# A change to a kernel

A Trainium2 kernel in Tile for eight cores. Each change is traced through the code before it is run; then its result is given, and at the end why.

## The inputs

From the reference program:

~~~python
D_MODEL = 1024
BATCH = 1
SEQ = 2048
DEPTH = 1
DEC_BATCH = 1
DEC_SEQ = 2048
PAST_LEN = 128
HEAD_DIM = 64
N_HEADS = 8
N_KV_HEADS = 2
Q_PER_KV = N_HEADS // N_KV_HEADS
ATTN_WIDTH = N_HEADS * HEAD_DIM
KV_WIDTH = N_KV_HEADS * HEAD_DIM
N_FGROUPS = 8
FGROUP_DIM = 64
F_WIDTH = N_FGROUPS * FGROUP_DIM
MIX_WIDTH = ATTN_WIDTH + F_WIDTH
IN_WIDTH = ATTN_WIDTH + 2 * KV_WIDTH + ATTN_WIDTH + F_WIDTH + F_WIDTH
PLE_DIM = 256
GRID_W = 64
Q_BLOCK = 128
ROPE_THETA = 10000.0
EPS = 1e-6
kernel_name = "hybrid_gqa_fnet_encoder"
_drawn_inputs = setup_float32
def setup_float32(seed: int = 0) -> dict:
    key = jax.random.key(0)
    ks = jax.random.split(key, 16)
    f32 = jnp.float32
    nrm = lambda k, shape, s: jax.random.normal(k, shape, f32) * s
    return {
        "x_prompt": nrm(ks[0], (BATCH, SEQ, D_MODEL), 1.0),
        "x_sample": nrm(ks[1], (DEC_BATCH, DEC_SEQ, D_MODEL), 1.0),
        "p_prompt": nrm(ks[2], (DEPTH, BATCH, SEQ, PLE_DIM), 1.0),
        "p_sample": nrm(ks[3], (DEPTH, DEC_BATCH, DEC_SEQ, PLE_DIM), 1.0),
        "g_norm": 1.0 + nrm(ks[4], (DEPTH, D_MODEL), 0.02),
        "w_in": nrm(ks[5], (DEPTH, D_MODEL, IN_WIDTH), D_MODEL ** -0.5),
        "g_q": 1.0 + nrm(ks[6], (DEPTH, HEAD_DIM), 0.02),
        "g_k": 1.0 + nrm(ks[7], (DEPTH, HEAD_DIM), 0.02),
        "w_fmix": nrm(ks[8], (DEPTH, N_FGROUPS, FGROUP_DIM, FGROUP_DIM), FGROUP_DIM ** -0.5),
        "w_out": nrm(ks[9], (DEPTH, MIX_WIDTH, D_MODEL), MIX_WIDTH ** -0.5),
        "g_ple": 1.0 + nrm(ks[10], (DEPTH, D_MODEL), 0.02),
        "w_ple_gate": nrm(ks[11], (DEPTH, D_MODEL, D_MODEL), D_MODEL ** -0.5),
        "w_ple": nrm(ks[12], (DEPTH, PLE_DIM, D_MODEL), PLE_DIM ** -0.5),
        "g_final": 1.0 + nrm(ks[13], (D_MODEL,), 0.02),
    }
def setup_float32(seed=0):
    import zlib
    import numpy as np
    out = dict(_drawn_inputs(seed))
    spreads = {}
    factors = {'g_norm': 7.738,
     'g_q': 8.0,
     'g_k': 8.0,
     'g_ple': 64.0,
     'g_final': 7.503,
     'p_prompt': 2.987,
     'p_sample': 2.979,
     'w_ple_gate': 4.461,
     'w_ple': 2.982}
    for name, (base, spread) in spreads.items():
        noise = np.random.default_rng([zlib.crc32(name.encode()), seed]).standard_normal(out[name].shape)
        drawn = base * np.exp(spread * noise) if base else spread * noise
        out[name] = __import__('jax').numpy.asarray(drawn.astype(out[name].dtype))
    for name, factor in factors.items():
        out[name] = (out[name] * factor).astype(out[name].dtype)
    return out
def setup_inputs():
    return {k: jnp.asarray(v).astype(jnp.bfloat16) for k, v in setup_float32(0).items()}
~~~

## The kernel

This version passes the check below.

~~~python
import numpy as np
import concourse.bass as bass
import concourse.tile as tile
from concourse import mybir
from concourse.libnrt import (
    TRN2_NUM_CORES_PER_NODE,
    PhysicalAddress,
    get_dma_mask_from_physical,
    logical_to_physical_core_id,
)
F16 = mybir.dt.float16
F32 = mybir.dt.float32
BF16 = mybir.dt.bfloat16
ALU = mybir.AluOpType
ACTF = mybir.ActivationFunctionType
AX = mybir.AxisListType
GROUP = [list(range(8))]
N, D, EPS = 2048, 1024, 1e-6
def input_shard_spec():
    return {}
def _tables():
    rows = N // 64
    inv = 10000.0 ** (-np.arange(16, dtype=np.float64) / 16)
    row = np.repeat(np.arange(rows), 64)[:, None] * inv[None]
    col = np.tile(np.arange(64), rows)[:, None] * inv[None]
    ang = np.concatenate([row, row, col, col], -1)
    cos, sin = np.cos(ang), np.sin(ang)
    sgn = np.where((np.arange(64) // 16) % 2 == 0, -1.0, 1.0)
    sin = sin * sgn
    rope = np.zeros((8, 128, 2, 2, 64), np.float16)
    i = np.arange(128)
    for j in range(8):
        for ab, tok in enumerate((128 * j + i, 1920 - 128 * j + i)):
            rope[j, :, ab, 0] = cos[tok]
            rope[j, :, ab, 1] = sin[tok]
    cs = np.zeros((8, 128, 8, 2, 129), np.float16)
    cx = np.zeros((8, 8, 2, 129), np.float16)
    sc = 1.0 / np.sqrt(N)
    for j in range(8):
        k = 128 * j + np.arange(129)
        for r in range(8):
            n = 128 * r + i
            th = 2 * np.pi * ((n[:, None] * k[None]) % N) / N
            cs[j, :, r, 0] = np.cos(th) * sc
            cs[j, :, r, 1] = np.sin(th) * sc
            th = 2 * np.pi * (((1920 - 128 * r) * k) % N) / N
            cx[j, r, 0] = np.cos(th) * sc
            cx[j, r, 1] = np.sin(th) * sc
    ch = np.zeros((64, 3, 4, 128), np.float16)
    nq = np.zeros((64, 8, 8), np.float16)
    cp = np.arange(64)
    for s in range(4):
        for c in range(32):
            a = 2 * np.pi * ((c * cp) % 64) / 64
            ch[:, 0, s, 32 * s + c] = np.cos(a) / 16
            ch[:, 1, s, 32 * s + c] = np.sin(a) / 16
            ch[:, 2, s, 32 * s + c] = -np.sin(a) / 16
    for g in range(8):
        nq[:, g, g] = np.where(cp % 2 == 0, 1.0, -1.0) / 16
    return rope, cs, cx, ch, nq, np.eye(128, dtype=np.float16)
def _senders():
    node = TRN2_NUM_CORES_PER_NODE
    plans = []
    for parity in (0, 1):
        phys = [logical_to_physical_core_id(lg, parity, trn_type="TRN2") for lg in range(node)]
        plans.append({ps: (lg % 8, phys[lg - lg % 8], get_dma_mask_from_physical(ps, phys[lg - lg % 8])) for lg, ps in enumerate(phys)})
    return plans
def kernel(tc, ins, outs):
    nc = tc.nc
    rope_d, cs_d, cx_d, ch_d, nq_d, id_d = [nc.inline_tensor(t, name=f"tbl{i}") for i, t in enumerate(_tables())]
    xs = [ins["x_prompt"], ins["x_sample"]]
    ps = [ins["p_prompt"], ins["p_sample"]]
    w_in = ins["w_in"][0].rearrange("(a p) c -> p a c", p=128)
    j = nc.sync.partition_id()
    offs = [j * 128, j * (-128) + 1920]
    from contextlib import ExitStack
    es = ExitStack()
    with es:
        P = es.enter_context(tc.tile_pool(name="persist", bufs=1))
        DR = es.enter_context(tc.tile_pool(name="dr", bufs=1, space=bass.MemoryType.DRAM))
        PS = es.enter_context(tc.tile_pool(name="ps", bufs=1, space=bass.MemoryType.PSUM))
        WK = es.enter_context(tc.tile_pool(name="wk", bufs=2))
        S1 = es.enter_context(tc.tile_pool(name="s1", bufs=1))
        W1 = es.enter_context(tc.tile_pool(name="w1", bufs=2))
        def misc(shape, dt=F32):
            return PS.tile(shape, dt, tag="m", bufs=1, name="m")
        def big(shape, dt=F32):
            return PS.tile(shape, dt, tag="S", bufs=3, name="S")
        us = S1.tile([128, 4, 1024], F16, tag="a1", name="us")
        ueo = S1.tile([128, 2, 8, 2, 128], F16, tag="a2", name="ueo")
        ue, uo = ueo[:, 0], ueo[:, 1]
        wf = S1.tile([128, 8, 512], BF16, tag="b1", name="wf")
        wfc = S1.tile([128, 8, 520], F16, tag="b2", name="wfc")
        wkv = S1.tile([128, 8, 256], BF16, tag="c", name="wkv")
        wq = S1.tile([128, 8, 512], BF16, tag="q", name="wq")
        uT = S1.tile([128, 8, 512], F16, tag="u", name="uT")
        wga = S1.tile([128, 8, 512], BF16, tag="ga", name="wga")
        wgf = S1.tile([128, 8, 512], BF16, tag="gf", name="wgf")
        ident = P.tile([128, 128], F16, name="ident")
        nc.scalar.dma_start(out=ident[:], in_=id_d[:, :])
        gn = P.tile([128, 8], BF16, name="gn")
        wfm = P.tile([64, 8, 64], BF16, name="wfm")
        cht = S1.tile([64, 3, 4, 128], F16, tag="d", name="cht")
        nqt = P.tile([64, 8, 8], F16, name="nqt")
        nc.scalar.dma_start(out=gn[:], in_=ins["g_norm"][0].rearrange("(a p) -> p a", p=128))
        xr = P.tile([128, 4, 1024], BF16, name="xr")
        for s in range(2):
            for ab in range(2):
                nc.sync.dma_start(out=xr[:, s * 2 + ab], in_=xs[s][0, bass.ds(offs[ab], 128), :])
        nc.sync.dma_start(out=wkv[:], in_=w_in[:, :, 512:768])
        rope = S1.tile([128, 2, 2, 64], F16, name="rope")
        nc.sync.dma_start(out=rope[:], in_=rope_d[bass.ds(j, 1)].rearrange("o p a b c -> (o p) a b c"))
        gqk = P.tile([128, 2, 64], BF16, name="gqk")
        nc.gpsimd.dma_start(out=gqk[:, 0], in_=ins["g_q"][0].partition_broadcast(128))
        nc.gpsimd.dma_start(out=gqk[:, 1], in_=ins["g_k"][0].partition_broadcast(128))
        nc.sync.dma_start(out=wf[:], in_=w_in[:, :, 1280:1792])
        nc.sync.dma_start(out=wq[:], in_=w_in[:, :, 0:512])
        pT = P.tile([128, 2, 512], BF16, name="pT")
        for s in range(2):
            for ab in range(2):
                b = s * 2 + ab
                nc.sync.dma_start_transpose(out=pT[:, :, b * 128:(b + 1) * 128], in_=ps[s][0, 0, bass.ds(offs[ab], 128), :])
        nc.sync.dma_start(out=wga[:], in_=w_in[:, :, 768:1280])
        gple = P.tile([128, 8], BF16, name="gple")
        cst = P.tile([128, 8, 2, 129], F16, name="cst")
        cxt = P.tile([8, 2, 129], F16, name="cxt")
        mhalf = P.tile([128, 16], F32, name="mhalf")
        nc.gpsimd.memset(mhalf[:], -0.5)
        mone = P.tile([128, 16], F32, name="mone")
        nc.gpsimd.memset(mone[:], -1.0)
        kvs = S1.tile([128, 2, 516], F16, name="kvs")
        kva = [P.tile([128, 8, 516], F16, name=f"kva{s}") for s in range(2)]
        ksw = [P.tile([128, 8, 256], F16, name=f"ksw{s}") for s in range(2)]
        gs = S1.tile([128, 2, 520], F16, name="gs")
        gall = [P.tile([128, 8, 520], F16, tag=f"gall{s}", name=f"gall{s}") for s in range(2)]
        vview = kvs[:, :, 256:516].rearrange("p s (b k c) -> p s b k c", b=2, k=2)
        for s in range(2):
            nc.gpsimd.memset(vview[:, s, :, :, 64:65], 2.0)
        wv = wf[:].rearrange("p a (g c) -> p a g c", g=8)
        cosv = wfc[:, :, 0:256].rearrange("p a (g c) -> p a g c", g=8)
        sinv = wfc[:, :, 264:520].rearrange("p a (g c) -> p a g c", g=8)
        nc.gpsimd.memset(sinv[:, :, :, 0:1], 0.0)
        nc.gpsimd.dma_start(out=wfm[:], in_=ins["w_fmix"][0].rearrange("g c d -> c g d"))
        nc.gpsimd.dma_start(out=nqt[:], in_=nq_d[:, :, :])
        ones = S1.tile([128, 512], BF16, name="ones")
        nc.vector.memset(ones[:], 0.0)
        gn32 = P.tile([128, 8], F32, name="gn32")
        nc.vector.tensor_copy(out=gn32[:], in_=gn[:])
        warm = P.tile([128, 8], F32, name="warm")
        nc.scalar.activation(out=warm[:], in_=mhalf[:, 0:8], func=ACTF.Exp)
        qz = P.tile([128, 8, 512], F16, name="qz")
        region = tc.manual_schedule(engines={mybir.EngineType.PE, mybir.EngineType.DVE, mybir.EngineType.Activation, mybir.EngineType.Pool, mybir.EngineType.SP})
        region.__enter__()
        wup = misc([128, 512])
        for _ in range(24):
            nc.tensor.matmul(wup[:], lhsT=ones[:, 0:128], rhs=ones[:], start=True, stop=True)
        ssx = P.tile([128, 4], F32, name="ssx")
        m4 = P.tile([128, 4], F32, name="m4")
        r4 = P.tile([128, 4], F32, name="r4")
        jx = S1.tile([128, 1024], BF16, tag="d", name="jx")
        def square(b, eng):
            if eng is nc.scalar:
                nc.scalar.activation(out=jx[:], in_=xr[:, b], func=ACTF.Square, accum_out=ssx[:, b:b + 1])
            else:
                nc.vector.scalar_tensor_tensor(out=us[:, b], in0=xr[:, b], scalar=1.0, in1=xr[:, b], op0=ALU.mult, op1=ALU.mult, accum_out=ssx[:, b:b + 1])
        def rnorm(s):
            c = slice(2 * s, 2 * s + 2)
            nc.vector.tensor_scalar(out=m4[:, c], in0=ssx[:, c], scalar1=1.0 / D, scalar2=EPS, op0=ALU.mult, op1=ALU.add)
            nc.gpsimd.tensor_tensor(out=r4[:, c], in0=m4[:, c], in1=mhalf[:, 0:2], op=ALU.pow)
        def scale(s):
            for b in (2 * s, 2 * s + 1):
                nc.vector.tensor_scalar(out=us[:, b], in0=xr[:, b], scalar1=r4[:, b:b + 1], scalar2=None, op0=ALU.mult)
        pxs = {}
        def trans(s):
            px = big([128, 8, 2, 128], F16)
            for ab in range(2):
                for a in range(8):
                    nc.tensor.transpose(px[:, a, ab], us[:, 2 * s + ab, a * 128:(a + 1) * 128], ident[:])
            pxs[s] = px
        def evac(s):
            px = pxs[s]
            for a in range(8):
                o, i = uT[:, a, s * 256:(s + 1) * 256], px[:, a].rearrange("p b t -> p (b t)")
                if a >= 4:
                    nc.scalar.activation(out=o, in_=i, func=ACTF.Copy, scale=gn32[:, a:a + 1])
                else:
                    nc.vector.tensor_scalar(out=o, in0=i, scalar1=gn32[:, a:a + 1], scalar2=None, op0=ALU.mult)
        tab = S1.tile([128, 2, 2, 2, 64], F16, name="tab")
        v = lambda a: a.rearrange("p (k h c) -> p k h c", k=2, h=2)
        def tabs(t):
            for ab in range(2):
                nc.vector.tensor_tensor(out=tab[:, t, ab, 0], in0=rope[:, ab, 0], in1=gqk[:, t], op=ALU.mult)
                nc.vector.tensor_tensor(out=v(tab[:, t, ab, 1]), in0=v(rope[:, ab, 1]), in1=v(gqk[:, t])[:, :, ::-1], op=ALU.mult)
        pks = {}
        def kvmm(s):
            pk = big([128, 2, 256])
            for ab in range(2):
                for a in range(8):
                    nc.tensor.matmul(pk[:, ab], lhsT=uT[:, a, s * 256 + ab * 128:s * 256 + ab * 128 + 128], rhs=wkv[:, a], start=a == 0, stop=a == 7)
            pks[s] = pk
        rot = lambda a: a.rearrange("p n (k h c) -> p n k h c", k=2, h=2)[:, :, :, ::-1]
        kst = {}
        def kcopy(s):
            kr = W1.tile([128, 4, 64], F16, tag="kr", name="kr")
            nc.scalar.copy(out=kr[:].rearrange("p (b h) c -> p b (h c)", b=2), in_=pks[s][:, :, 0:128])
            nc.scalar.copy(out=vview[:, s, :, :, 0:64], in_=pks[s][:, :, 128:256].rearrange("p b (h c) -> p b h c", h=2))
            kst[s] = kr
        def knorm(s):
            kr = kst[s]
            sq = W1.tile([128, 4, 64], BF16, tag="ksq", bufs=1, name="ksq")
            nc.vector.tensor_tensor(out=sq[:], in0=kr[:], in1=kr[:], op=ALU.mult)
            ss = W1.tile([128, 4], F32, tag="kss", name="kss")
            nc.vector.tensor_reduce(out=ss[:], in_=sq[:], axis=AX.X, op=ALU.add)
            nc.vector.tensor_scalar(out=ss[:], in0=ss[:], scalar1=1.0 / 64, scalar2=EPS, op0=ALU.mult, op1=ALU.add)
            rs = W1.tile([128, 4], F32, tag="krs", name="krs")
            nc.gpsimd.tensor_tensor(out=rs[:], in0=ss[:], in1=mhalf[:, 0:4], op=ALU.pow)
            kst[s] = kr, rs
        def krope(s):
            kr, rs = kst[s]
            kt1 = W1.tile([128, 4, 64], F16, tag="kt1", name="kt1")
            kt2 = W1.tile([128, 4, 64], F16, tag="kt2", bufs=1, name="kt2")
            for ab in range(2):
                bs = slice(ab * 2, ab * 2 + 2)
                nc.vector.tensor_tensor(out=kt1[:, bs], in0=kr[:, bs], in1=tab[:, 1, ab, 0].unsqueeze(1).to_broadcast([128, 2, 64]), op=ALU.mult)
                nc.vector.tensor_tensor(out=rot(kt2[:, bs])[:, :, :, ::-1], in0=rot(kr[:, bs]), in1=v(tab[:, 1, ab, 1]).unsqueeze(1).to_broadcast([128, 2, 2, 2, 16]), op=ALU.mult)
            nc.vector.tensor_tensor(out=kt1[:], in0=kt1[:], in1=kt2[:], op=ALU.add)
            kst[s] = kt1, rs
        def kmul(s):
            kt1, rs = kst[s]
            kn = W1.tile([128, 4, 64], F16, tag="kn", name="kn")
            nc.vector.tensor_tensor(out=kn[:], in0=kt1[:], in1=rs[:].unsqueeze(2).to_broadcast([128, 4, 64]), op=ALU.mult)
            kst[s] = kn
        def ktr(s):
            kn = kst[s]
            pt = misc([128, 2, 128], F16)
            for b in range(2):
                nc.tensor.transpose(pt[:, b], kn[:, b * 2:b * 2 + 2].rearrange("p h c -> p (h c)"), ident[:])
            nc.vector.tensor_copy(out=kvs[:, s, 0:256].rearrange("p (b t) -> p b t", b=2), in_=pt[:])
        def fold_w(aa, e):
            for a in aa:
                e.tensor_tensor(out=cosv[:, a, :, 1:32], in0=wv[:, a, :, 1:32], in1=wv[:, a, :, 63:32:-1], op=ALU.add)
                e.tensor_tensor(out=sinv[:, a, :, 1:32], in0=wv[:, a, :, 1:32], in1=wv[:, a, :, 63:32:-1], op=ALU.subtract)
        def fold_u(s):
            A = uT[:, :, s * 256:s * 256 + 128]
            B = uT[:, :, s * 256 + 128:s * 256 + 256]
            nc.vector.tensor_tensor(out=ue[:, :, s, 1:128], in0=A[:, :, 1:128], in1=B[:, :, 127:0:-1], op=ALU.add)
            nc.vector.tensor_tensor(out=uo[:, :, s, 1:128], in0=A[:, :, 1:128], in1=B[:, :, 127:0:-1], op=ALU.subtract)
            nc.vector.tensor_copy(out=ue[:, :, s, 0:1], in_=A[:, :, 0:1])
            nc.vector.tensor_copy(out=uo[:, :, s, 0:1], in_=A[:, :, 0:1])
        def gmm(s):
            pg = big([128, 2, 512])
            for t, (u_, lo, n_) in enumerate(((ue, 0, 264), (uo, 264, 256))):
                for a in range(8):
                    nc.tensor.matmul(pg[:, t, 0:n_], lhsT=u_[:, a, s], rhs=wfc[:, a, lo:lo + n_], start=a == 0, stop=a == 7)
            for t, (lo, n_) in enumerate(((0, 264), (264, 256))):
                nc.scalar.copy(out=gs[:, s, lo:lo + n_], in_=pg[:, t, 0:n_])
        gx = S1.tile([2, 520], F16, name="gx")
        def gxmm():
            px = big([2, 2, 512])
            for t, (lo, n_) in enumerate(((0, 264), (264, 256))):
                for a in range(8):
                    nc.tensor.matmul(px[:, t, 0:n_], lhsT=uT[:, a, 128::256], rhs=wfc[:, a, lo:lo + n_], start=a == 0, stop=a == 7)
            for t, (lo, n_) in enumerate(((0, 264), (264, 256))):
                c = nc.scalar.copy(out=gx[:, lo:lo + n_], in_=px[:, t, 0:n_])
            return c
        def q(b, pq):
            for a in range(8):
                nc.tensor.matmul(pq[:], lhsT=uT[:, a, b * 128:(b + 1) * 128], rhs=wq[:, a], start=a == 0, stop=a == 7)
                if a % 2:
                    yield 526
            yield "E"
            qr = W1.tile([128, 8, 64], F16, tag="qr", name="qr")
            qsq = W1.tile([128, 8, 64], F32, tag="qsq", bufs=1, name="qsq")
            nc.scalar.copy(out=qr[:], in_=pq[:].rearrange("p (h c) -> p h c", h=8))
            yield "E"
            nc.scalar.activation(out=qsq[:], in_=qr[:], func=ACTF.Square)
            yield "E"
            qss = W1.tile([128, 8], F32, tag="qss", name="qss")
            nc.vector.tensor_reduce(out=qss[:], in_=qsq[:], axis=AX.X, op=ALU.add)
            nc.vector.tensor_scalar(out=qss[:], in0=qss[:], scalar1=64 * EPS, scalar2=None, op0=ALU.add)
            qrs = W1.tile([128, 8], F32, tag="qrs", name="qrs")
            nc.gpsimd.tensor_tensor(out=qrs[:], in0=qss[:], in1=mhalf[:, 0:8], op=ALU.pow)
            qt1 = W1.tile([128, 8, 64], F16, tag="qt1", bufs=1, name="qt1")
            qt2 = W1.tile([128, 8, 64], F16, tag="qt2", bufs=1, name="qt2")
            nc.vector.tensor_tensor(out=qt1[:], in0=qr[:], in1=tab[:, 0, b % 2, 0].unsqueeze(1).to_broadcast([128, 8, 64]), op=ALU.mult)
            nc.vector.tensor_tensor(out=rot(qt2[:])[:, :, :, ::-1], in0=rot(qr[:]), in1=v(tab[:, 0, b % 2, 1]).unsqueeze(1).to_broadcast([128, 8, 2, 2, 16]), op=ALU.mult)
            nc.vector.tensor_tensor(out=qt1[:], in0=qt1[:], in1=qt2[:], op=ALU.add)
            yield "E"
            qn = W1.tile([128, 4, 2, 64], F16, tag="qn", bufs=1, name="qn")
            for kv in range(2):
                nc.vector.tensor_tensor(out=qn[:, :, kv], in0=qt1[:, kv * 4:kv * 4 + 4], in1=qrs[:, kv * 4:kv * 4 + 4].unsqueeze(2).to_broadcast([128, 4, 64]), op=ALU.mult)
            yield (1,)
            pt = misc([128, 8, 128], F16)
            for h in range(8):
                for d in range(2):
                    nc.tensor.transpose(pt[d * 64:d * 64 + 64, h], qn[:, h % 4, h // 4], ident[:])
            yield "E"
            nc.vector.tensor_copy(out=qz[:, :, b * 128:(b + 1) * 128], in_=pt[:])
        wc = P.tile([128, 3, 4, 128], F16, name="wc")
        wn = P.tile([8, 4, 128], F16, name="wn")
        mixT = P.tile([128, 8, 512], F16, name="mixT")
        def fprep():
            for t in range(3):
                yield
                pw = misc([128, 8, 64])
                for g in range(8):
                    nc.tensor.matmul(pw[:, g], lhsT=cht[:, t, g % 4], rhs=wfm[:, g], start=True, stop=True)
                nc.scalar.copy(out=wc[:, t], in_=pw[:].rearrange("p (a g) c -> p a (g c)", a=4))
            yield
            pw = misc([8, 8, 64])
            for g in range(8):
                nc.tensor.matmul(pw[:, g], lhsT=nqt[:, g], rhs=wfm[:, g], start=True, stop=True)
            nc.scalar.copy(out=wn[:], in_=pw[:].rearrange("p (a g) c -> p a (g c)", a=4))
        def run(gen):
            for _ in gen:
                pass
        square(0, nc.scalar)
        square(1, nc.vector)
        rnorm(0)
        square(2, nc.scalar)
        square(3, nc.vector)
        rnorm(1)
        scale(0)
        trans(0)
        tabs(1)
        scale(1)
        evac(0)
        trans(1)
        kvmm(0)
        tabs(0)
        evac(1)
        kvmm(1)
        kcopy(0)
        kcopy(1)
        fold_w((5, 6, 7), nc.gpsimd)
        fold_w((0, 1), nc.vector)
        nc.vector.tensor_copy(out=cosv[:, :, :, 0], in_=wv[:, :, :, 0])
        nc.vector.tensor_copy(out=wfc[:, :, 256:264], in_=wv[:, :, :, 32])
        knorm(0)
        krope(0)
        knorm(1)
        kmul(0)
        q0 = q(0, big([128, 512]))
        for _ in range(6):
            next(q0)
        ktr(0)
        krope(1)
        kmul(1)
        ktr(1)
        gxd = DR.tile([8, 2, 520], F16, name="gxd")
        nc.sync.dma_start(out=cht[:], in_=ch_d[:, :, :, :])
        nc.sync.dma_start(out=cst[:], in_=cs_d[bass.ds(j, 1)].rearrange("o p r t k -> (o p) r t k"))
        nc.sync.dma_start(out=cxt[:], in_=cx_d[bass.ds(j, 1)].rearrange("o r t k -> (o r) t k"))
        with tc.collective(replica_groups=GROUP, shared_outs=[kva[0][:], kva[1][:], gall[0][:], gall[1][:], gxd[:]], sems=5) as cc:
            incs = []
            def bc(i, dst, src, pat):
                incs.append(cc.remote_dma_broadcast_einops(dst[:], src, remote_sem=cc.sems[i], repeat=pat))
            bc(0, kva[0], kvs[:, 0], "R p f -> S p R f")
            bc(1, kva[1], kvs[:, 1], "R p f -> S p R f")
            fold_w((4,), nc.gpsimd)
            fold_w((2, 3), nc.vector)
            gxmm()
            bc(2, gxd, gx[:], "R p f -> S R p f")
            fold_u(0)
            fold_u(1)
            q1 = q(1, big([128, 512]))
            for _ in range(6):
                next(q1)
            fp = fprep()
            next(fp)
            gmm(0)
            next(fp)
            bc(3, gall[0], gs[:, 0], "R p f -> S p R f")
            gmm(1)
            next(fp)
            bc(4, gall[1], gs[:, 1], "R p f -> S p R f")
            run(q0)
            run(fp)
            for i, dst in enumerate((kva[0], kva[1], gxd, gall[0], gall[1])):
                cc.wait_inc(cc.sems[i], incs[i], acquire=[dst[:]])
        gxa = P.tile([8, 2, 520], F16, name="gxa")
        for g in range(2):
            nc.sync.dma_start(out=ksw[0][64 * g:64 * g + 64], in_=kva[0][64 - 64 * g:128 - 64 * g, :, 0:256])
        loads = [
            lambda: nc.sync.dma_start(out=wgf[:, 0:4], in_=w_in[:, 0:4, 1792:2304]),
            lambda: nc.sync.dma_start(out=wgf[:, 4:8], in_=w_in[:, 4:8, 1792:2304]),
            lambda: nc.sync.dma_start(out=gxa[:], in_=gxd[:]),
            lambda: nc.sync.dma_start(out=ksw[1][0:64], in_=kva[1][64:128, :, 0:256]),
            lambda: nc.sync.dma_start(out=ksw[1][64:128], in_=kva[1][0:64, :, 0:256]),
            lambda: nc.sync.dma_start(out=gple[:], in_=ins["g_ple"][0].rearrange("(a p) -> p a", p=128)),
        ]
        gas = P.tile([128, 4, 512], F16, name="gas")
        gfs = P.tile([128, 4, 512], F16, name="gfs")
        def silu2(pp, dst):
            th = WK.tile([128, 512], F16, tag="th", name="th")
            raw = WK.tile([128, 512], F16, tag="raw", name="raw")
            yield "E"
            nc.scalar.copy(out=raw[:], in_=pp[:])
            yield "E"
            nc.scalar.activation(out=th[:], in_=raw[:], func=ACTF.Tanh, scale=0.5)
            nc.gpsimd.tensor_tensor(out=th[:], in0=th[:], in1=raw[:], op=ALU.mult)
            nc.gpsimd.tensor_tensor(out=dst, in0=th[:], in1=raw[:], op=ALU.add)
        def ga(b):
            pp = (big if late[0] else misc)([128, 512])
            for a in range(8):
                nc.tensor.matmul(pp[:], lhsT=uT[:, a, b * 128:(b + 1) * 128], rhs=wga[:, a], start=a == 0, stop=a == 7)
                if a % 2:
                    yield 526
            yield from silu2(pp, gas[:, b])
        def gf(g):
            pp = (big if late[0] else misc)([128, 512])
            for a in range(8):
                nc.tensor.matmul(pp[:], lhsT=wgf[:, a, g * 128:(g + 1) * 128], rhs=uT[:, a], start=a == 0, stop=a == 7)
                if a % 2:
                    yield 526
            yield from silu2(pp, gfs[:, g])
        def dft(s):
            ut = WK.tile([128, 5, 129], F16, tag="ut", name="ut")
            for ms in (((0, 0, 128, 0), (1, 128, 128, 0), (2, 256, 8, 0)), ((3, 264, 128, 1), (4, 392, 128, 1))):
                pu = (big if late[0] else misc)([128, 3, 129])
                for m, lo, n_, cs_ in ms:
                    o = pu[0:n_, m % 3]
                    for r in range(8):
                        nc.tensor.matmul(o, lhsT=gall[s][:, r, lo:lo + n_], rhs=cst[:, r, cs_], start=r == 0, stop=False)
                    nc.tensor.matmul(o, lhsT=gxa[:, s, lo:lo + n_], rhs=cxt[:, cs_], start=False, stop=True)
                    yield 650
                yield "E"
                m0 = ms[0][0]
                nc.scalar.copy(out=ut[:, m0:m0 + 2], in_=pu[:, m0 % 3:m0 % 3 + 2])
                if m0 == 0:
                    nc.scalar.copy(out=ut[0:8, 2], in_=pu[0:8, 2])
                yield (2,)
            for g2 in range(2):
                pm = (big if late[0] else misc)([128, 2, 256])
                for gi in range(2):
                    g = g2 * 2 + gi
                    for ab in range(2):
                        kk = slice(0, 128) if ab == 0 else slice(128, 0, -1)
                        o = pm[:, gi, ab * 128:(ab + 1) * 128]
                        nc.tensor.matmul(o, lhsT=wc[:, 0, g], rhs=ut[:, g // 2, kk], start=True, stop=False)
                        nc.tensor.matmul(o, lhsT=wc[:, 2 - ab, g], rhs=ut[:, 3 + g // 2, kk], start=False, stop=False)
                        nc.tensor.matmul(o, lhsT=wn[:, g], rhs=ut[0:8, 2, kk], start=False, stop=True)
                    yield 450
                yield "E"
                g = 4 + g2 * 2
                nc.vector.tensor_tensor(out=mixT[:, g:g + 2, s * 256:(s + 1) * 256], in0=pm[:], in1=gfs[:, g2 * 2:g2 * 2 + 2, s * 256:(s + 1) * 256], op=ALU.mult)
                yield (2,)
        late = [False]
        thin = [False]
        negm = P.tile([128, 4, 8, 2], F32, name="negm")
        heads = [0, 4, 1, 5, 2, 6, 3, 7]
        groups = [heads[0:2], heads[2:3], heads[3:5], heads[5:6], heads[6:8]]
        ats = {}
        def combine(b, gi, O):
            grp = groups[gi]
            nh = len(grp)
            i0 = heads.index(grp[0])
            at = ats[b]
            Ob = WK.tile([128, nh, 2, 65], F32, tag=f"Ob{nh}", name="Ob")
            nc.scalar.copy(out=Ob[:], in_=O)
            w = WK.tile([128, nh, 4], F32, tag=f"w{nh}", name="w")
            nc.scalar.activation(out=w[:, :, 1], in_=wd[:, b, i0:i0 + nh], func=ACTF.Exp)
            nc.gpsimd.tensor_tensor(out=Ob[:, :, 0], in0=Ob[:, :, 0], in1=w[:, :, 1:2].to_broadcast([128, nh, 65]), op=ALU.mult)
            nc.gpsimd.tensor_tensor(out=Ob[:, :, 0], in0=Ob[:, :, 0], in1=Ob[:, :, 1], op=ALU.add)
            nc.gpsimd.tensor_tensor(out=w[:, :, 2], in0=Ob[:, :, 0, 64], in1=mone[:, 0:nh], op=ALU.pow)
            nc.gpsimd.tensor_tensor(out=Ob[:, :, 1, 0:64], in0=Ob[:, :, 0, 0:64], in1=w[:, :, 2:3].to_broadcast([128, nh, 64]), op=ALU.mult)
            for hi, h in enumerate(grp):
                nc.gpsimd.tensor_tensor(out=at[:, h * 64:(h + 1) * 64], in0=Ob[:, hi, 1, 0:64], in1=gas[:, b, h * 64:(h + 1) * 64], op=ALU.mult)
        def mixt(b):
            pt = (big if late[0] else misc)([128, 4, 128], F16)
            for i in range(4):
                nc.tensor.transpose(pt[:, i], ats[b][:, i * 128:(i + 1) * 128], ident[:])
            yield "E"
            nc.vector.tensor_copy(out=mixT[:, 0:4, b * 128:(b + 1) * 128], in_=pt[:])
        wd = P.tile([128, 4, 8], F32, name="wd")
        Oall = PS.tile([128, 3, 2, 65], F32, tag="O", bufs=1, name="O")
        units = [(b, gi, hi, h, hf) for b in range(4) for gi, grp in enumerate(groups) for hi, h in enumerate(grp) for hf in range(2)]
        Os = {}
        prts = {}
        pend = []
        LAG, EARLY = 7, 5
        F2 = {}
        Ss = {}
        def qk(u):
            b, gi, hi, h, hf = units[u]
            s, kv = b // 2, h // 4
            S = big([128, 1024])
            for c in (0, 1) * (2 if thin[0] else 1):
                r0 = hf * 4 + c * 2
                half = (kv + c) % 2 if u >= EARLY else kv
                rows = slice(half * 64, half * 64 + 64)
                src = (kva if half == kv else ksw)[s]
                nc.tensor.matmul(S[:, c * 512:(c + 1) * 512].rearrange("p (r t) -> p r t", r=2), lhsT=qz[rows, h, b * 128:(b + 1) * 128], rhs=src[rows, r0:r0 + 2, 0:256], start=True, stop=True)
            Ss[u] = S
        def mx(u):
            b, gi, hi, h, hf = units[u]
            i = heads.index(h)
            S = Ss[u]
            nm = negm[:, b, i, hf:hf + 1]
            nc.vector.tensor_reduce(out=nm, in_=S[:], axis=AX.X, op=ALU.max, negate=True)
            if hf == 1:
                nc.vector.tensor_tensor(out=nm, in0=nm, in1=negm[:, b, i, 0:1], op=ALU.min)
                nc.gpsimd.tensor_tensor(out=wd[:, b, i:i + 1], in0=nm, in1=negm[:, b, i, 0:1], op=ALU.subtract)
            Ss[u] = S, nm
        def ex(u):
            S, nm = Ss.pop(u)
            pr = WK.tile([128, 1024], F16, tag="pr", bufs=4, name="pr")
            nc.scalar.activation(out=pr[:], in_=S[:], func=ACTF.Exp, bias=nm, scale=1.0)
            prT = WK.tile([128, 8, 128], F16, tag="prT", bufs=5, name="prT")
            nc.sync.dma_start_transpose(out=prT[:], in_=pr[:])
            prts[u] = prT
        def pv(u):
            b, gi, hi, h, hf = units[u]
            s, kv = b // 2, h // 4
            nh = len(groups[gi])
            if hi == 0 and hf == 0:
                if gi == 0:
                    ats[b] = WK.tile([128, 512], F16, tag="at", name="at")
                Os[b, gi] = Oall[:, 0:2] if nh == 2 else Oall[:, 2:3]
            O = Os[b, gi]
            prT = prts.pop(u)
            for t in range(8):
                r, t2 = hf * 4 + t // 2, t % 2
                v0 = 256 + t2 * 130 + kv * 65
                nc.tensor.matmul(O[:, hi, hf], lhsT=prT[:, t], rhs=kva[s][:, r, v0:v0 + 65], start=t == 0, stop=t == 7)
            if hi == nh - 1 and hf == 1:
                combine(b, gi, O)
                if gi == len(groups) - 1:
                    pend.append((u + LAG + 4, mixt(b)))
        w_o = ins["w_out"][0].rearrange("(a p) c -> p a c", p=128)
        w_g = ins["w_ple_gate"][0].rearrange("(a p) c -> p a c", p=128)
        def get(n, shape, dt, tag):
            F2[n] = S1.tile(shape, dt, tag=tag, name=n)
            return F2[n]
        get("wo0", [128, 4, 1024], BF16, "a1")
        get("wo1", [128, 4, 1024], BF16, "a2")
        get("wg0", [128, 4, 1024], BF16, "b1")
        get("wg1", [128, 4, 1024], BF16, "b2")
        get("wple", [128, 2, 1024], BF16, "c")
        get("gfin", [128, 1024], BF16, "d")
        F2["wo"] = [F2[f"wo{a // 4}"][:, a % 4] for a in range(8)]
        F2["wg"] = [F2[f"wg{a // 4}"][:, a % 4] for a in range(8)]
        for n_, src in (("wo", w_o), ("wg", w_g)):
            for a in range(0, 8, 2):
                loads.append(lambda n_=n_, src=src, a=a: nc.sync.dma_start(out=F2[f"{n_}{a // 4}"][:, a % 4:a % 4 + 2], in_=src[:, a:a + 2]))
            if n_ == "wo":
                loads.append(lambda: nc.sync.dma_start(out=F2["wple"][:], in_=ins["w_ple"][0].rearrange("(a p) c -> p a c", p=128)))
        loads.append(lambda: nc.sync.dma_start(out=F2["gfin"][:], in_=ins["g_final"][:].partition_broadcast(128)))
        def open2():
            get("pl", [128, 4, 1024], F16, "q")
            get("yb", [128, 4, 1024], BF16, "u")
            get("hy", [128, 4, 1024], F16, "ga")
            get("tj", [128, 4, 1024], F16, "gf")
            return
            yield
        def open3():
            F2["h"] = P.tile([128, 4, 1024], F16, tag="gall0", name="h4")
            return
            yield
        halves = [slice(0, 512), slice(512, 1024)]
        def ple(b):
            for hs in halves:
                pp = (big if late[0] else misc)([128, 512])
                for a in range(2):
                    nc.tensor.matmul(pp[:], lhsT=pT[:, a, b * 128:(b + 1) * 128], rhs=F2["wple"][:, a, hs], start=a == 0, stop=a == 1)
                nc.scalar.activation(out=F2["pl"][:, b, hs], in_=pp[:], func=ACTF.Copy, scale=0.5)
                yield 526
        def rstd(ss, c, tag):
            v_ = WK.tile([128, 1], F32, tag=tag + "v", name="rv")
            nc.gpsimd.tensor_scalar(out=v_[:], in0=ss[:], scalar1=c * 4096.0 / D, scalar2=c * EPS, op0=ALU.mult, op1=ALU.add)
            r_ = WK.tile([128, 1], F32, tag=tag + "r", name="rr")
            nc.gpsimd.tensor_tensor(out=r_[:], in0=v_[:], in1=mhalf[:, 0:1], op=ALU.pow)
            return r_
        hts, r1s, r2s, ys, hTs = {}, {}, {}, {}, {}
        def half_psum(late):
            return [None, None]
        def outp(b, late):
            wo = F2["wo"]
            tk = slice(b * 128, (b + 1) * 128)
            h = F2["h"][:, b]
            ss = WK.tile([128, 1], F32, tag="hss", name="hss")
            phs = half_psum(late)
            for i, hs in enumerate(halves):
                o = (big if late else misc)([128, 512])[:]
                for n_, a in enumerate((4, 5, 6, 7, 0, 1, 2, 3)):
                    nc.tensor.matmul(o, lhsT=mixT[:, a, tk], rhs=wo[a][:, hs], start=a == 4, stop=a == 3)
                    if n_ % 2:
                        yield 526
                nc.vector.tensor_tensor(out=h[:, hs], in0=o, in1=xr[:, b, hs], op=ALU.add)
            jk = F2["tj"][:, 2 + b % 2]
            nc.scalar.activation(out=jk, in_=h, func=ACTF.Square, scale=1.0 / 64, accum_out=ss[:])
            r1s[b] = rstd(ss, 4.0, "a")
            hts[b] = h
        def trh(b):
            h = hts[b]
            hT = F2["hy"][:, b % 2].rearrange("p (a t) -> p a t", a=8)
            pt = big([128, 8, 128], F16)
            for i in range(8):
                nc.tensor.transpose(pt[:, i], h[:, i * 128:(i + 1) * 128], ident[:])
            for i4 in range(2):
                nc.vector.tensor_tensor(out=hT[:, i4 * 4:i4 * 4 + 4], in0=pt[:, i4 * 4:i4 * 4 + 4], in1=gple[:, i4 * 4:i4 * 4 + 4].unsqueeze(2).to_broadcast([128, 4, 128]), op=ALU.mult)
            hTs[b] = hT
        def gate(b, late):
            wg, pl = F2["wg"], F2["pl"]
            h, hT = hts[b], hTs[b]
            y = F2["hy"][:, 2 + b % 2]
            th = F2["tj"][:, b % 2]
            phs = half_psum(late)
            for q_, hs in enumerate(halves):
                o = (big if late else misc)([128, 512])[:]
                for a in range(8):
                    nc.tensor.matmul(o, lhsT=hT[:, a], rhs=wg[a][:, hs], start=a == 0, stop=a == 7)
                    if a % 2:
                        yield 526
                nc.scalar.activation(out=th[:, hs], in_=o, func=ACTF.Tanh, scale=r1s[b][:])
                nc.vector.scalar_tensor_tensor(out=y[:, hs], in0=th[:, hs], scalar=1.0, in1=pl[:, b, hs], op0=ALU.add, op1=ALU.mult)
                nc.vector.tensor_tensor(out=y[:, hs], in0=y[:, hs], in1=h[:, hs], op=ALU.add)
            jk = F2["tj"][:, 2 + b % 2]
            ss2 = WK.tile([128, 1], F32, tag="yss", name="yss")
            nc.scalar.activation(out=jk, in_=y, func=ACTF.Square, scale=1.0 / 64, accum_out=ss2[:])
            r2s[b] = rstd(ss2, 1.0, "b")
            ys[b] = y
        def ybo(b):
            for hs in (halves if b == 3 else [slice(0, 1024)]):
                nc.vector.scalar_tensor_tensor(out=F2["yb"][:, b, hs], in0=ys[b][:, hs], scalar=r2s[b][:], in1=F2["gfin"][:, hs], op0=ALU.mult, op1=ALU.mult)
        DONE = object()
        queue = [ga(0), ga(1), ("q", 2), ga(2), ("q", 3), ga(3)] + [gf(g) for g in range(4)] + [open2(), dft(0), dft(1), open3()] + [ple(b) for b in range(4)]
        pend.append((1, q1))
        cur, credit, hold = None, 0, 0
        post = []
        for u in range(64 + LAG):
            if u < 64:
                qk(u)
            if u >= LAG:
                pv(u - LAG)
            if u == 63:
                late[0] = True
            if u == 64:
                queue.append(outp(0, True))
            credit = min(credit, 0) + (2100 if u < 4 else 1052)
            used = False
            npost = []
            while credit > 0 and (u >= hold or late[0]):
                if cur is None:
                    due = [p for p in pend if p[0] <= u]
                    if due:
                        pend.remove(due[0])
                        cur = due[0][1]
                    elif queue:
                        cur = queue.pop(0)
                        if isinstance(cur, tuple):
                            cur = q(cur[1], misc([128, 512]))
                    else:
                        break
                c = next(cur, DONE)
                if c is DONE:
                    cur = None
                elif isinstance(c, tuple):
                    pend.append((u + c[0], cur))
                    cur = None
                elif c == "E":
                    npost.append(cur)
                    cur = None
                    hold = u + 2
                    used = True
                    if not late[0]:
                        break
                else:
                    used = True
                    credit -= c
            thin[0] = u < 64 and not used
            if u < 64:
                mx(u)
            if 1 <= u <= 64:
                ex(u - 1)
                if u >= 2 and u % 2 == 0 and loads:
                    loads.pop(0)()
            todo, post = post + npost, []
            for g_ in todo:
                c = next(g_, DONE)
                if c == "E":
                    post.append(g_)
                elif isinstance(c, tuple):
                    pend.append((u + c[0], g_))
                elif c is not DONE:
                    pend.append((u + 1, g_))
        print("left", len(queue), len(loads), [p[0] for p in pend], len(post))
        for g_ in post + ([cur] if cur else []) + [p[1] for p in pend if p[1] not in post] + queue:
            run(g_)
        recv = DR.tile([4, 8, 128, 1024], BF16, name="recv")
        plans = _senders()
        node = TRN2_NUM_CORES_PER_NODE
        alike = plans[0] == plans[1]
        yb = F2["yb"]
        jj = nc.sync.partition_id()
        with tc.collective(replica_groups=GROUP, shared_outs=[recv[:]], sems=5) as cc:
            def send(b):
                cuts = halves if b == 3 else [slice(0, 1024)]
                for arm in tc.SwitchCoreId([mybir.EngineType.Pool], n=node if alike else 4 * node):
                    pl_ = plans[arm.node_id_4 & 1]
                    rank, dst, mask = pl_[arm.pa.phys]
                    if rank == 0 and b == 0:
                        cc.wait_entry_barrier(synchronizes=[recv[:]])
                    for i, hs in enumerate(cuts):
                        if rank == 0:
                            total = sum(bin(m_).count("1") for r_, d_, m_ in pl_.values() if d_ == arm.pa.phys and r_ != 0)
                            cc.wait_inc(cc.sems[b + i], total, acquire=[recv[b, :, :, hs]])
                        else:
                            pa = PhysicalAddress.from_phys(dst)
                            cc.remote_dma(recv[b, rank, :, hs], yb[:, b, hs], remote_sem=cc.sems[b + i], pid=pa.pnc, routing_id=pa.rid, dma_engine_mask=mask)
                s, ab = b // 2, b % 2
                r0 = 0 if ab == 0 else 1920
                nc.sync.dma_start(out=outs[s][0, r0:r0 + 128, :], in_=yb[:, b])
                with tc.If(jj == 0):
                    for hs in cuts:
                        for r in range(1, 8):
                            r0 = 128 * r if ab == 0 else 1920 - 128 * r
                            nc.sync.dma_start(out=outs[s][0, r0:r0 + 128, hs], in_=recv[b, r, :, hs])
            run(outp(1, True))
            trh(0)
            run(gate(0, True))
            run(outp(2, True))
            trh(1)
            ybo(0)
            send(0)
            run(gate(1, True))
            run(outp(3, True))
            trh(2)
            ybo(1)
            send(1)
            run(gate(2, True))
            trh(3)
            ybo(2)
            send(2)
            run(gate(3, True))
            ybo(3)
            send(3)
        region.__exit__(None, None, None)
~~~

## The check

Each version is built for the chip and then run in the instruction-level simulator with its race detector on. The run must end, and the outputs must be finite and agree with the reference within bounds. A version can fail by a data race, a semaphore race, a deadlock, NaN or inf, wrong values, a read of memory that it has not written, or a refusal by the build. The simulator fills memory that was never written with NaN and refuses most reads of bytes that still belong to an earlier tile. Tile gives a tile its slot at its first write; tiles of one tag take their slots in the order in which the code first writes them, while other ready work may be reordered; a deadlock over slots is found when the kernel is built.

## Change 1, to the kernel above

~~~diff
--- before.py
+++ after.py
@@ -300,17 +300,14 @@
         wn = P.tile([8, 4, 128], F16, name="wn")
         mixT = P.tile([128, 8, 512], F16, name="mixT")
         def fprep():
-            for t in range(3):
-                yield
+            for t in range(4):
+                n_ = 128 if t < 3 else 8
                 pw = misc([128, 8, 64])
                 for g in range(8):
-                    nc.tensor.matmul(pw[:, g], lhsT=cht[:, t, g % 4], rhs=wfm[:, g], start=True, stop=True)
-                nc.scalar.copy(out=wc[:, t], in_=pw[:].rearrange("p (a g) c -> p a (g c)", a=4))
-            yield
-            pw = misc([8, 8, 64])
-            for g in range(8):
-                nc.tensor.matmul(pw[:, g], lhsT=nqt[:, g], rhs=wfm[:, g], start=True, stop=True)
-            nc.scalar.copy(out=wn[:], in_=pw[:].rearrange("p (a g) c -> p a (g c)", a=4))
+                    nc.tensor.matmul(pw[0:n_, g], lhsT=cht[:, t, g % 4] if t < 3 else nqt[:, g], rhs=wfm[:, g], start=True, stop=True)
+                yield "E"
+                nc.scalar.copy(out=wc[:, t] if t < 3 else wn[:], in_=pw[0:n_].rearrange("p (a g) c -> p a (g c)", a=4))
+                yield (1,)
         def run(gen):
             for _ in gen:
                 pass
@@ -333,7 +330,7 @@
         kcopy(0)
         kcopy(1)
         fold_w((5, 6, 7), nc.gpsimd)
-        fold_w((0, 1), nc.vector)
+        fold_w((0, 1, 2, 3), nc.vector)
         nc.vector.tensor_copy(out=cosv[:, :, :, 0], in_=wv[:, :, :, 0])
         nc.vector.tensor_copy(out=wfc[:, :, 256:264], in_=wv[:, :, :, 32])
         knorm(0)
@@ -357,25 +354,26 @@
                 incs.append(cc.remote_dma_broadcast_einops(dst[:], src, remote_sem=cc.sems[i], repeat=pat))
             bc(0, kva[0], kvs[:, 0], "R p f -> S p R f")
             bc(1, kva[1], kvs[:, 1], "R p f -> S p R f")
-            fold_w((4,), nc.gpsimd)
-            fold_w((2, 3), nc.vector)
+            fold_w((4,), nc.vector)
+            next(q0)
             gxmm()
             bc(2, gxd, gx[:], "R p f -> S R p f")
             fold_u(0)
+            next(q0)
             fold_u(1)
+            next(q0)
+            gmm(0)
+            bc(3, gall[0], gs[:, 0], "R p f -> S p R f")
+            next(q0)
+            gmm(1)
+            bc(4, gall[1], gs[:, 1], "R p f -> S p R f")
+            run(q0)
             q1 = q(1, big([128, 512]))
             for _ in range(6):
                 next(q1)
             fp = fprep()
             next(fp)
-            gmm(0)
             next(fp)
-            bc(3, gall[0], gs[:, 0], "R p f -> S p R f")
-            gmm(1)
-            next(fp)
-            bc(4, gall[1], gs[:, 1], "R p f -> S p R f")
-            run(q0)
-            run(fp)
             for i, dst in enumerate((kva[0], kva[1], gxd, gall[0], gall[1])):
                 cc.wait_inc(cc.sems[i], incs[i], acquire=[dst[:]])
         gxa = P.tile([8, 2, 520], F16, name="gxa")
@@ -624,7 +622,7 @@
             for hs in (halves if b == 3 else [slice(0, 1024)]):
                 nc.vector.scalar_tensor_tensor(out=F2["yb"][:, b, hs], in0=ys[b][:, hs], scalar=r2s[b][:], in1=F2["gfin"][:, hs], op0=ALU.mult, op1=ALU.mult)
         DONE = object()
-        queue = [ga(0), ga(1), ("q", 2), ga(2), ("q", 3), ga(3)] + [gf(g) for g in range(4)] + [open2(), dft(0), dft(1), open3()] + [ple(b) for b in range(4)]
+        queue = [fp, ga(0), ga(1), ("q", 2), ga(2), ("q", 3), ga(3)] + [gf(g) for g in range(4)] + [open2(), dft(0), dft(1), open3()] + [ple(b) for b in range(4)]
         pend.append((1, q1))
         cur, credit, hold = None, 0, 0
         post = []
~~~

### Trace

1. The hunks in order.
 - `fprep`: four trips of one loop, full-height `misc` tile (tag "m", one bank, one slot), rows 0:8 used for `t == 3`; yields become `"E"` after the matmuls and `(1,)` after the copy. Touches `wc`, `wn`, `cht`, `nqt`, `wfm`.
 - `fold_w((0, 1), nc.vector)` takes slices 0 to 3; writes `wfc`.
 - In the collective: slice 4 moves to `nc.vector`; the steps of `q0` are spread between `gxmm`, `fold_u`, `gmm`; `q1` starts after `gmm(1)`; `fp` is stepped only twice and `run(fp)` goes.
 - `queue` gains `fp` at its head, in front of `ga(0)`.

2. Is every slice of `wfc` folded before `gxmm`? Slices 5, 6, 7 go to `nc.gpsimd`, 0 to 3 and then 4 to `nc.vector`, making eight. Columns 0 and 256:264 are copied for all slices, and `sinv[..., 0:1]` is memset. The `tensor_tensor` reads two bf16 SBUF operands and writes F16, legal on VectorE. All precede `gxmm` in code order. Closed.

3. The steps of `q0`. Before the collective six `next` calls run: four 526 yields, the `"E"`, then the copy into `qr` and another `"E"`. The four new calls do the Square; the statistics and rope; the `qn` products; and the transposes into `misc`. `run(q0)` then copies into `qz[:, :, 0:128]`. That is before `qk(0)` reads it. `qsq`, `qt1`, `qt2`, `qn` have one buffer each, and `q1` first writes `qsq` after `q0` has ended, so their order is sound.

4. PSUM. `big` has three slots of two banks (six), "m" one bank, and `Oall` is 3*2*65*4 = 1560 bytes, one bank: eight in all. The `big` order is now `q0`, `gxmm`, `gmm(0)`, `gmm(1)`, `q1`; each tile has its evacuating copies in code before a fourth tile wants its slot (`q0`'s `qr` copy before `gmm(1)`, for one). No cycle is seen.

5. `fprep` shapes. `pw` is `[128, 8, 64]` F32, 2048 bytes, one bank. For `t == 3`, `nqt[:, g]` is `[64, 8]`, so output `pw[0:8, g]` has 8 rows, matching `wn` `[8, 4, 128]`. Each matmul is start and stop at once, so no partial sum is lost. The two `next(fp)` calls do `t = 0` matmuls and the copy into `wc[:, 0]`. Three trips remain for the queue.

6. Where does the main loop reach them? The rules: an `"E"` from `cur` sets `hold = u + 2` and breaks, and `todo = post + npost` steps the generator once more in the same trip. `pend` starts as `[(1, q1)]`.
 - u=0: `q1` is not due, so `queue.pop(0)` is `fp`. `t = 1` matmuls, `"E"`, `hold = 2`; at the trip's end the copy to `wc[:, 1]`, `(1,)`, so `pend` is `[(1, q1), (1, fp)]`.
 - u=1: `u >= hold` is false; nothing.
 - u=2: `q1` is first due: Square, `"E"`, `hold = 4`; trip's end: statistics and rope, `"E"`, into `post`.
 - u=3: held; `q1` makes `qn` and yields `(1,)`, `pend` `[(1, fp), (4, q1)]`.
 - u=4: `fp`, `t = 2`, `hold = 6`, copy, `pend` `[(4, q1), (5, fp)]`.
 - u=6: `q1` transposes, `hold = 8`, then the copy into `qz[:, :, 128:256]`; it ends. `qk(16)` needs this at u=16, so that read is served.
 - u=8: `fp`, `t = 3`, `hold = 10`, copy to `wn`, `pend` `[(9, fp)]`.
 - u=9: held.
 - u=10: `fp` returns `DONE`; only now does `ga(0)` leave the queue.

7. Who needs `ga(0)`? `combine` reads `gas[:, b, h * 64:(h + 1) * 64]`. `groups[0]` is heads 0 and 4, so units 0 to 3 of b=0; `hi == nh - 1 and hf == 1` holds at unit 3. With `LAG` 7, `pv(3)` runs at u=10. In the loop body `pv(u - LAG)` stands before the `while credit > 0` block, so `combine(0, 0, O)` is issued in trip 10 ahead of even the first matmul of `ga(0)`.

8. Could `gas[:, 0]` be written elsewhere first? `gas` comes from the persist pool with `name="gas"`, and its only writer is the last line of `silu2`, `out=dst`, called from `ga(b)`. No memset covers it. From u=10 the credit of 1052 pays two 526 yields, u=11 the other two, and at u=12 comes the `"E"`, with the raw copy at that trip's end and the Tanh and final add at u=13. `combine(0, 1)` for unit 5 comes at u=12 and is early too. Tracking follows code order, so the later write waits for the read and not the reverse. A semaphore cannot mend this.

9. Comparison with the earlier queue: `ga(0)` was popped at u=0, spent 4*526 = 2104 of the 2100 credit, gave its `"E"` at u=1 and wrote `gas[:, 0]` at u=2, eight trips before `combine(0, 0)`. The three held steps of `fp`, alternating with `q1`, consumed that margin.

10. Remaining places. `cht` (tag "d") is last read at u=4, while the `gfin` load is the sixteenth of `loads`, at u=32. `wc` and `wn` are complete by u=8, well before `dft(0)`. The five `incs` still match sems 0 to 4 and the waits list the same destinations. `ga(1)` starts roughly four trips after `ga(0)`, ahead of `combine(1, 0)` at u=26. None of these adds a failure.

11. Weighing: the code order itself, on any schedule, places the GpSimd multiply of `combine(0, 0)` before the first write of `gas`. The bytes read were never written under that tile; if the read executed it would bring NaN into `at`. As the unwritten read comes first, the forecast is a failure on a read of never-written memory, with a NaN or a build refusal as the lesser possibilities.

Verdict before the run: it reads memory that it has not written, or goes out of bounds (chance of passing: 3 in 100).

### Result

The version read memory that it had not written, or went out of bounds.

~~~text
concourse.bass_interp.WorkerFailure: Worker process crashed during simulation: 1 (exit code 1), 2 (exit code 1), 3 (exit code 1), 4 (exit code 1), 5 (exit code 1), 6 (exit code 1), 7 (exit code 1), 8 (exit code 1)
Worker 1 raised RuntimeError: Attempt to read data for sbuf tensor gas_530 (id: 74) accessed memory that's uninitialized
(The other workers' errors are in this exception's `raised`, and on stderr.)
~~~

## Trying a fix

Steps 7 and 8 of the trace found it: the message's `gas_530` is the tile `gas`, read by `combine(0, 0, O)` before `ga(0)` writes `gas[:, 0]`. The `fp` at the head of `queue` is the fault; it has to follow `ga(0)`, yet read `cht` before the `gfin` load at u=32.

~~~diff
--- before.py
+++ after.py
@@ -623,5 +623,5 @@
                 nc.vector.scalar_tensor_tensor(out=F2["yb"][:, b, hs], in0=ys[b][:, hs], scalar=r2s[b][:], in1=F2["gfin"][:, hs], op0=ALU.mult, op1=ALU.mult)
         DONE = object()
-        queue = [fp, ga(0), ga(1), ("q", 2), ga(2), ("q", 3), ga(3)] + [gf(g) for g in range(4)] + [open2(), dft(0), dft(1), open3()] + [ple(b) for b in range(4)]
+        queue = [ga(0), fp, ga(1), ("q", 2), ga(2), ("q", 3), ga(3)] + [gf(g) for g in range(4)] + [open2(), dft(0), dft(1), open3()] + [ple(b) for b in range(4)]
         pend.append((1, q1))
         cur, credit, hold = None, 0, 0
~~~

`ga(0)` writes `gas[:, 0]` at u=2, `q1` ends at u=5, and `fp` runs at u=7, 9 and 11, before the `gfin` load. `ga(1)` then ends at u=16 against a read at u=26. The new risk is the tail: `dft(0)` starts at u=57 and overlaps `dft(1)` and `ple` in the three `big` slots. Recounted, every slot is evacuated in code before an inline evacuation needs it, so a pass is likely. Chance of passing: 88 in 100.

The patched version passed the check.

The run confirms that with `ga(0)` ahead of `fp` the read of `gas` finds written bytes, and that no second fault appears; the patched version was not run on a chip. It cures the fault: the write is now issued before the read. Every other line of the change stays; it gives up only `fp`'s place in front of `ga(0)`. The recount of the `big` slots in the tail fits the pass, but no run tested it alone.

## Why change 1 failed

The rule is that of code order: a read is ordered after writes already issued, not after one issued three trips later. Before the change `ga(0)` was protected by standing first in `queue`, where no hold of `fp` or `q1` could come between it and the fixed trip of `pv(3)`.

A chip would be harmed too (not run): the multiply would take leftover SBUF bytes into `at`, which `mixt` carries to the output.

The trace in hindsight. The forecast was right. Step 7 decided it, by placing `pv(u - LAG)` before the credit loop at u=10, with step 6 supplying the trip in which `ga(0)` is first popped; both hold. The result settles step 11's doubt between an unwritten read, NaN and a build refusal: the program was built, and the simulator stopped at the read of `gas`. Step 10's view that the other places add no failure fits the pass of the patched version, which keeps those lines.

To carry over. When work is put into a hand-scheduled queue, rerun the loop with its holds and credits, and check that each tile's writer is still issued, in code order, before its first fixed-time reader.
